# A change to a kernel

A Trainium2 kernel in raw Bass for eight cores. Each change is traced through the code before it is run; then its result is given, and at the end why.

## The inputs

From the reference program:

~~~python
D_MODEL = 1024
BATCH = 8
SEQ = 4096
DEPTH = 2
D_MIX = D_MODEL
D_A = D_MIX // 2
D_B = D_MIX - D_A
CHUNK = 128
H_A = 4
HD_A = D_A // H_A
H_B = 4
HD_B = D_B // H_B
CONV_W = 31
D_FF = 4 * D_MODEL
IN_COLS = 2 * D_A + 2 * D_B
EPS = 1e-6
def setup_inputs(seed: int = 0) -> dict:
    key = jax.random.key(seed)
    ks = jax.random.split(key, 20)
    f32 = jnp.float32
    nrm = lambda k, shape, scale: jax.random.normal(k, shape, f32) * scale
    return {
        "x": jax.random.normal(ks[0], (BATCH, SEQ, D_MODEL), f32),
        "norm1_g": 1.0 + nrm(ks[1], (DEPTH, D_MODEL), 0.05),
        "w_in": nrm(ks[2], (DEPTH, D_MODEL, IN_COLS), D_MODEL ** -0.5),
        "sgu_ln_g": 1.0 + nrm(ks[3], (DEPTH, D_A), 0.05),
        "sgu_ln_b": nrm(ks[4], (DEPTH, D_A), 0.02),
        "sgu_w": nrm(ks[5], (DEPTH, H_A, CHUNK, CHUNK), CHUNK ** -0.5),
        "sgu_b": 1.0 + nrm(ks[6], (DEPTH, H_A, CHUNK), 0.1),
        "conv_w": nrm(ks[7], (DEPTH, CONV_W, D_B), CONV_W ** -0.5),
        "conv_b": nrm(ks[8], (DEPTH, D_B), 0.02),
        "conv_ln_g": 1.0 + nrm(ks[9], (DEPTH, D_B), 0.05),
        "conv_ln_b": nrm(ks[10], (DEPTH, D_B), 0.02),
        "w_out": nrm(ks[11], (DEPTH, D_MIX, D_MODEL), D_MIX ** -0.5),
        "norm2_g": 1.0 + nrm(ks[12], (DEPTH, D_MODEL), 0.05),
        "w_ff1": nrm(ks[13], (DEPTH, D_MODEL, D_FF), D_MODEL ** -0.5),
        "w_ff2": nrm(ks[14], (DEPTH, D_FF, D_MODEL), D_FF ** -0.5),
        "final_g": 1.0 + nrm(ks[15], (D_MODEL,), 0.05),
    }
~~~

## The kernel

This version passes the check below. Parts that the changes do not touch are left out, as marked.

~~~python
import numpy as np
from contextlib import ExitStack
import concourse.bass as bass
import concourse.mybir as mybir
from concourse.bass_utils import run_bass_kernel_spmd
F32 = mybir.dt.float32
BF16 = mybir.dt.bfloat16
AF = mybir.ActivationFunctionType
ALU = mybir.AluOpType
AX = mybir.AxisListType
D = 1024
T = 4096
NL = 2
TP = 2048
NPAIR = T // TP
NSTEP = NPAIR * NL
NT = TP // 512
DFF = 4096
EPS = 1e-6
NSLOT = 5
NREQ = 40
KW = 31
PH = 8
CH = 16
GA = 128 // CH
NM = TP // PH
NQ = (KW - 1 + PH - 1) // PH + 1
HALO = NQ - 1
NS = NQ * PH
O_G1, O_G2, O_GF, O_SLG, O_SLB, O_CB, O_CG, O_CBE = 0, 16, 32, 40, 48, 56, 120, 184
NPV = 248
T_WS, T_BIAS = 0, 1024
NPT = 2048
NTAP = 64 * NS
class Events:
    def __init__(self, nc, stack, noted, strict):
        self.nc, self.stack, self.noted, self.strict = nc, stack, noted, strict
        self.sems, self.count = {}, {}
    def sem(self, name):
        if name not in self.sems:
            self.sems[name] = self.stack.enter_context(self.nc.semaphore("s_" + name))
        return self.sems[name]
    def up(self, name, *key, by=1):
        self.count[name] = self.count.get(name, 0) + by
        self.noted[(name,) + key] = self.count[name]
        return self.sem(name), by
    def at(self, name, *key):
        v = self.noted[(name,) + key] if self.strict else self.noted.get((name,) + key, 1)
        return self.sem(name), v
class Engine:
    def __init__(self, e):
        self.e, self.seen = e, {}
    def wait_ge(self, sem, value):
        if self.seen.get(sem.name, 0) < value:
            self.e.wait_ge(sem, value)
            self.seen[sem.name] = value
def build_pass(noted, place, strict):
    nc = bass.Bass("TRN2", target_bir_lowering=False)
    xT = nc.dram_tensor("xT", [D, T], F32, kind="ExternalInput").ap()
    w_in = nc.dram_tensor("w_in", [2 * D, 2048], F32, kind="ExternalInput").ap()
    w_out = nc.dram_tensor("w_out", [2 * D, D], F32, kind="ExternalInput").ap()
    w_ff1 = nc.dram_tensor("w_ff1", [2 * D, DFF], F32, kind="ExternalInput").ap()
    w_ff2 = nc.dram_tensor("w_ff2", [2 * DFF, D], F32, kind="ExternalInput").ap()
    pv_d = nc.dram_tensor("pv", [128, NPV], F32, kind="ExternalInput").ap()
    pt_d = nc.dram_tensor("pt", [128, NPT], F32, kind="ExternalInput").ap()
    tp_d = nc.dram_tensor("tp", [128, NTAP], F32, kind="ExternalInput").ap()
    outT = nc.dram_tensor("outT", [D, T], F32, kind="ExternalOutput").ap()
    xsd = nc.dram_tensor("xsd", [D, TP], F32, kind="Internal").ap()
    tapd = nc.dram_tensor("tapd", [8, 128, 5120], BF16, kind="Internal").ap()
    wmd = nc.dram_tensor("wmd", [128, 1024], BF16, kind="Internal").ap()
    spd = nc.dram_tensor("spd", [4, 128, TP], BF16, kind="Internal").ap()
    gad = nc.dram_tensor("gad", [4, 128, TP], BF16, kind="Internal").ap()
    st = ExitStack()
    sb = lambda name, shape, dt: st.enter_context(nc.sbuf_tensor(name, shape, dt))
    XR = sb("X", [128, 3, 8, 512], F32)
    H = sb("H", [128, 8, TP], BF16)
    U = sb("U", [128, 4, TP], BF16)
    VF = sb("VF", [128, 16, 512], BF16)
    GPC = sb("GP", [128, 4, GA, HALO + NM], BF16)
    W = sb("W", [128, NSLOT, 8, 512], BF16)
    RT = sb("RT", [128, 4, 512], F32)
    NSD = sb("NSD", [128, 2, 512], F32)
    SQN = sb("SQN", [128, 8, 512], BF16)
    TAIL = sb("TAIL", [128, 2, 4, GA, HALO], BF16)
    PV = sb("PV", [128, NPV], F32)
    TAPS = sb("TAPS", [128, 64, NS], BF16)
    MASK = sb("MASK", [128, CH], BF16)
    WM = sb("WM", [128, 8, 128], BF16)
    ADD = sb("ADD", [128, 8, 128], F32)
    ONESB = sb("ONESB", [128, 128], BF16)
    ONESJ = sb("ONESJ", [128, 128], BF16)
    NEGJ = sb("NEGJ", [128, 128], BF16)
    CBS = sb("CBS", [128, 8], F32)
    CBC = sb("CBC", [128, 64], F32)
    ST = sb("ST", [128, 16, 6], F32)
    MV = sb("MV", [128, 16, 2], F32)
    SDV = sb("SDV", [128, 16], F32)
    RV = sb("RV", [128, 16], F32)
    EPSC = sb("EPSC", [128, 1], F32)
    PSA = st.enter_context(nc.psum_tensor("ps", [128, 4096], F32))
    ev = Events(nc, st, noted, strict)
    up, at = ev.up, ev.at
    def bank(b, n=1):
        return PSA[:, b * 512:(b + n) * 512]
    tsl = lambda t: slice(t * 512, (t + 1) * 512)
    pvc = lambda off, i: PV[:, off + i: off + i + 1]
    VN = VF
    Fb = VF[:].rearrange("p (t h) c -> p t h c", t=2)
    VF_f32 = VF[:].rearrange("p a b -> p (a b)").bitcast(F32)
    PT = VF_f32[:, 0:NPT]
    NJF = VF_f32[:, NPT:NPT + 128]
    WMN = VF[:].rearrange("p a b -> p (a b)")[:, 2 * NPT + 256:2 * NPT + 256 + 1024]
    RTB = RT[:].rearrange("p a b -> p (a b)").bitcast(BF16)
    ug = lambda t, h: RTB[:, ((4 * t + h) % 8) * 512:((4 * t + h) % 8 + 1) * 512]
    GV = SQN[:].rearrange("p a b -> p (a b)").bitcast(F32)
    def gv(n):
        return RT[:, n % 4, :] if n // 4 % 2 == 0 else GV[:, (n % 4) * 512:(n % 4 + 1) * 512]
    cview = lambda gi: GPC[:, gi, :, :].rearrange("p a m -> p (a m)")[:, 0:TP]
    chunked = lambda ap: ap.rearrange("p (n j c) -> p n j c", j=PH, n=4)
    def phased(ap, t):
        return ap.rearrange("p (j n c) -> p n j c", j=PH, c=16)[:, 4 * t:4 * t + 4, :, :]
    even = lambda s: 1 - s % 2
    xs = lambda s, t: (even(s), 1 - even(s), 2, even(s))[t]
# ... lines 124 to 132 left out
    def relu_no(s, q, t, hc):
        return (((s * 2 + t // 2) * 4 + q) * 2 + t % 2) * 8 + hc
    def gate_order(s):
        if s == 0:
            return ([(t, gi) for t in range(2) for gi in range(4)] + [(2, 0), (2, 1), (2, 2), (3, 0), (3, 1), (3, 2)],
                    [(2, 3), (3, 3)], [])
        return ([(0, 0), (1, 0), (2, 0), (0, 1), (1, 1), (2, 1), (3, 0), (3, 1), (0, 2), (1, 2), (2, 2)],
                [(3, 2), (0, 3), (1, 3)], [(2, 3), (3, 3)])
# ... lines 141 to 143 left out
    slot = lambda r: r % NSLOT
    R_VAL, R_GATE, R_V, R_U = 0, 1, 2, 3
    r_wo = lambda t, og: (4 if t < 2 else 22) + og
    r_w1 = lambda t, q, k: (6 if t < 2 else 24) + 4 * q + k
    r_w2 = lambda t, q, k: (8 if t < 2 else 26) + 4 * q + k
    def slot_left(s, r):
        if r < 4:
            return (("ps_val", s, *gates(s)[-1]), ("ps_gate", s, *gates(s)[-1]), ("ps_v", s, 15), ("ps_u", s, 3, 3))[r]
        b, k = divmod(r - 4, 18)
        t = 2 * b + 1
        if k < 2:
            return ("ps_wo", s, t, 4 * k + 3)
        q, k = divmod(k - 2, 4)
        return ("ps_ff1", s, q, t, 4 * k + 3) if k < 2 else ("ps_ff2", s, q, t, 4 * (k - 2) + 3)
    def slot_free(s, r):
        g = NREQ * s + r - NSLOT
        return slot_left(*divmod(g, NREQ)) if g >= 0 else None
    def norm_x(kind, s, t, dc):
        if kind == "n2":
            return ("xo", s, t, dc)
        if kind == "nf":
            return ("xf", s, 3, t, dc)
        if s % 2 == 1:
            return ("xf", s - 1, 3, t, dc)
        return ("xl%d_%d" % (t, dc),) if s == 0 else ("nl%d" % (dc // 4), s, t)
    def norm_in(kind, s, t, dc):
        if kind == "n1":
            k = xs(s - 1, t) if s % 2 == 1 else xfirst(s, t)
        else:
            k = xs(s, t)
        return XR[:, k, dc, :]
    def sq_buf(kind, s, dc):
        if kind == "n1" and s == 0:
            return SQN[:, dc, :]
        if dc < 6:
            return GV[:, (0, 1, 2, 1, 2, 1)[dc] * 512:][:, 0:512]
        return SQN[:, 4 if dc == 6 else 7, :]
    norm_left = lambda kind, s, t: ("fin", s, t, 7) if kind == "nf" else ("h", kind, s, t, 7)
    carried = lambda s, t: ("n1", s + 1, t) if s % 2 == 0 else ("nf", s, t)
    last_before_v = lambda s: ("nf", s - 1, 3) if s == 2 else ("n1", s, 3)
    def tensor_program():
        pe = Engine(nc.tensor)
        mm = nc.tensor.matmul
        emptied_by = {}
        turn = {"banks": [0], "i": 0}
        used = []
        norms = []
        def banks(*bs):
            turn["banks"], turn["i"] = bs, 0
        def low_banks():
            banks(*[b for b in range(4) if b not in used], *[b for b in used if b < 4])
        def take(ps_event, emptied, b=None):
            if b is None:
                b = turn["banks"][turn["i"] % len(turn["banks"])]
                turn["i"] += 1
            if b in emptied_by:
                pe.wait_ge(*at(*emptied_by[b]))
            emptied_by[b] = emptied
            if b in used:
                used.remove(b)
            used.append(b)
            place[ps_event] = b
            return b
        def norm_sum(kind, s, t):
            place["norm_no", kind, s, t] = len(norms)
            place["norm", len(norms)] = (kind, s, t)
            norms.append((kind, s, t))
            b = take(("ps_ss", kind, s, t), ("ln", kind, s, t))
            if kind == "n1" and s == 0:
                for dc in range(8):
                    pe.wait_ge(*at("sq", kind, s, t, dc))
                    ins = mm(bank(b), lhsT=ONESB[:], rhs=SQN[:, dc, :], start=(dc == 0), stop=(dc == 7))
            else:
                pe.wait_ge(*at("sq_sum", kind, s, t, 5))
                mm(bank(b), lhsT=ONESB[:], rhs=SQN[:, 6, :], start=True, stop=False)
                for dc in (6, 7):
                    pe.wait_ge(*at("sq", kind, s, t, dc))
                    ins = mm(bank(b), lhsT=ONESB[:], rhs=sq_buf(kind, s, dc), start=False, stop=(dc == 7))
            ins.then_inc(*up("ps_ss", kind, s, t))
        def weight_ready(s, r, quarter=None):
            if s == 0 and r < 2:
                pe.wait_ge(*at("wq%d_%d" % (r, quarter // 2)))
            else:
                pe.wait_ge(*at("w%d" % slot(r), s, r))
        def glu(s, t, gi):
            for nm, r, done in (("ps_gate", R_GATE, ("sig", s, t, gi)), ("ps_val", R_VAL, ("glu", s, t, gi))):
                b = take((nm, s, t, gi), done)
                weight_ready(s, r, gi)
                for dc in range(8):
                    pe.wait_ge(*at("h", "n1", s, t, dc))
                    ins = mm(bank(b), lhsT=W[:, slot(r), dc, gi * 128:(gi + 1) * 128], rhs=H[:, dc, tsl(t)],
                             start=(dc == 0), stop=(dc == 7))
                ins.then_inc(*up(nm, s, t, gi))
        def conv(s, gi):
            for k in range(4):
                take(("ps_conv", s, gi, k), ("cev", s, gi, 2 * k + 1), 4 + k)
            pe.wait_ge(*at("gp_in%d" % gi, s))
            pe.wait_ge(*at("gp_halo", s))
            taps = taps_of(s, gi)
            for a in range(GA):
                if s < 2:
                    pe.wait_ge(*at("tap_dve" if (s, gi) == (0, 0) else "tap_pool", s, gi, a // 4))
                else:
                    pe.wait_ge(*at("tl%d" % gi, s))
                o = bank(4 + a // 2)[:, (a % 2) * NM:(a % 2 + 1) * NM]
                for q in range(NQ):
                    ins = mm(o, lhsT=taps[:, (a * NQ + q) * 128:(a * NQ + q + 1) * 128], rhs=GPC[:, gi, a, HALO - q:HALO - q + NM],
                             start=(q == 0), stop=(q == NQ - 1))
            ins.then_inc(*up("ps_conv", s, gi))
        def center(s, gi):
            b = take(("ps_mean", s, gi), ("mean", s, gi))
            pe.wait_ge(*at("cs", s, gi))
            mm(bank(b)[:, 0:NM], lhsT=NEGJ[:], rhs=cs_of(s, gi), start=True, stop=True).then_inc(*up("ps_mean", s, gi))
        def var(s, gi):
            b = take(("ps_var", s, gi), ("cln", s, gi))
            pe.wait_ge(*at("csq", s, gi))
            for a in range(GA):
                ins = mm(bank(b)[:, 0:NM], lhsT=ONESJ[:], rhs=csq_of(s, gi)[:, a * NM:(a + 1) * NM], start=(a == 0), stop=(a == GA - 1))
            ins.then_inc(*up("ps_var", s, gi))
        def v(s, n):
            b = take(("ps_v", s, n), ("gv", s, n))
            weight_ready(s, R_V)
            for dc in range(8):
                pe.wait_ge(*at("h", "n1", s, n // 4, dc))
                ins = mm(bank(b), lhsT=H[:, dc, n * 128:(n + 1) * 128], rhs=W[:, slot(R_V), dc, :], start=(dc == 0), stop=(dc == 7))
            ins.then_inc(*up("ps_v", s, n))
        def u(s, t, h):
            b = take(("ps_u", s, t, h), ("u", s, t, h))
            weight_ready(s, R_U)
            for dc in range(8):
                ins = mm(bank(b), lhsT=W[:, slot(R_U), dc, h * 128:(h + 1) * 128], rhs=H[:, dc, tsl(t)],
                         start=(dc == 0), stop=(dc == 7))
            ins.then_inc(*up("ps_u", s, t, h))
        def sgu(s, h, cg):
            b = take(("ps_sgu", s, h, cg), ("sgb", s, h, cg))
            pe.wait_ge(*at("wm"))
            for i in range(4):
                pe.wait_ge(*at("vn", s, cg * 4 + i))
                ins = mm(bank(b)[:, i * 128:(i + 1) * 128], lhsT=VN[:, cg * 4 + i, h * 128:(h + 1) * 128],
                         rhs=WM[:, (s % 2) * 4 + h, :], start=True, stop=True)
            ins.then_inc(*up("ps_sgu", s, h, cg))
        def wout(s, t, dco, b, kcs, first=True, last=True):
            r = r_wo(t, dco // 4)
            weight_ready(s, r)
            for kc in kcs:
                if kc < 4:
                    pe.wait_ge(*at("mix_a", s, t, kc))
                    rhs = U[:, kc, tsl(t)]
                else:
                    pe.wait_ge(*at("gt_in%d" % (kc - 4), s))
                    rhs = phased(cview(kc - 4), t)
                ins = mm(bank(b), lhsT=W[:, slot(r), kc, (dco % 4) * 128:(dco % 4 + 1) * 128], rhs=rhs,
                         start=(first and kc == kcs[0]), stop=(last and kc == kcs[-1]))
            if last:
                ins.then_inc(*up("ps_wo", s, t, dco))
        def ff1(s, q, t, hc):
            r = r_w1(t, q, hc // 4)
            b = take(("ps_ff1", s, q, t, hc), ("f", s, q, t, hc))
            weight_ready(s, r)
            for dc in range(8):
                pe.wait_ge(*at("h", "n2", s, t, dc))
                ins = mm(bank(b), lhsT=W[:, slot(r), dc, (hc % 4) * 128:(hc % 4 + 1) * 128], rhs=H[:, dc, tsl(t)],
                         start=(dc == 0), stop=(dc == 7))
            ins.then_inc(*up("ps_ff1", s, q, t, hc))
        def ff2(s, q, t, dco):
            r = r_w2(t, q, dco // 4)
            b = take(("ps_ff2", s, q, t, dco), ("xf", s, q, t, dco))
            weight_ready(s, r)
            for hc in range(8):
                pe.wait_ge(*at("f", s, q, t, hc))
                ins = mm(bank(b), lhsT=W[:, slot(r), hc, (dco % 4) * 128:(dco % 4 + 1) * 128], rhs=Fb[:, t % 2, hc, :],
                         start=(hc == 0), stop=(hc == 7))
            ins.then_inc(*up("ps_ff2", s, q, t, dco))
        banks(0, 1, 2, 3, 4, 5, 6, 7)
        pe.wait_ge(*at("const", "onesb"))
        norm_sum("n1", 0, 0)
        for s in range(NSTEP):
            first, second, third = gate_order(s)
            for i, (t, gi) in enumerate(first):
                if i == len(first) - 3:
                    low_banks()
                glu(s, t, gi)
                if s == 0 and i in first_sums:
                    norm_sum("n1", 0, first_sums[i])
                if s > 0 and i == 0:
                    norm_sum(*carried(s - 1, 3))
            if s == 0:
                pe.wait_ge(*at("const", "cbs"))
                b = take(("ps_cb",), ("const", "cbc"))
                mm(bank(b)[:, 0:8], lhsT=NJF, rhs=CBS[:], start=True, stop=True).then_inc(*up("ps_cb"))
            conv(s, 0)
            for i, (t, gi) in enumerate(second):
# ... lines 336 to 350 left out
            if s == 0:
                pe.wait_ge(*at("wm"))
                for l in range(2):
                    b = take(("ps_ws", l), ("const", "add%d" % l))
                    mm(bank(b), lhsT=ONESB[:], rhs=WM[:, l * 4:l * 4 + 4, :].rearrange("p a t -> p (a t)"),
                       start=True, stop=True).then_inc(*up("ps_ws", l))
            for n in range(4, 12):
                v(s, n)
# ... lines 359 to 376 left out
            for blk in range(2):
# ... lines 378 to 406 left out
                    for dco in range(8):
                        ff2(s, q, tb, dco)
                        if s == 1 and blk == 1 and dco == 0:
                            norm_sum("n1", 2, q)
                for hc in range(8):
                    ff1(s, 3, ta, hc)
                for dco in range(8):
                    ff2(s, 3, ta, dco)
                for hc in range(8):
                    ff1(s, 3, tb, hc)
                    if hc == 1:
                        norm_sum(*carried(s, ta))
                for dco in range(8):
                    ff2(s, 3, tb, dco)
                    if s == 1 and blk == 1 and dco == 5:
                        norm_sum("n1", 2, 3)
        norm_sum("nf", NSTEP - 1, 3)
    def vector_program():
        dve = Engine(nc.vector)
        vec = nc.vector
        def h_op(kind, s, t, dc):
            dve.wait_ge(*at("rstd", kind, s, t))
            dve.wait_ge(*at(*norm_x(kind, s, t, dc)))
            out, x, ns = H[:, dc, tsl(t)], norm_in(kind, s, t, dc), NSD[:, place["norm_no", kind, s, t] % 2, :]
            if kind == "n2":
                dve.wait_ge(*at("ps_v", s, 4 * t + 3))
                dve.wait_ge(*at("ps_u", s, t, 3))
            elif s > 0:
                dve.wait_ge(*at("ps_ff1", s - 1, 3, t, 7))
            vec.scalar_tensor_tensor(out=out, in0=x, scalar=pvc(O_G1 if kind == "n1" else O_G2, (s % 2) * 8 + dc), in1=ns,
                                     op0=ALU.mult, op1=ALU.mult).then_inc(*up("h", kind, s, t, dc))
        def final_op(s, t, dc):
            dve.wait_ge(*at("rstd", "nf", s, t))
            dve.wait_ge(*at("xf", s, 3, t, dc))
            no = place["norm_no", "nf", s, t]
            x = norm_in("nf", s, t, dc)
            vec.scalar_tensor_tensor(out=x, in0=x, scalar=pvc(O_GF, dc), in1=NSD[:, no % 2, :],
                                     op0=ALU.mult, op1=ALU.mult).then_inc(*up("fin", s, t, dc))
        def carry_op(s, t, dc):
            if s % 2 == 0:
                h_op("n1", s + 1, t, dc)
            else:
                final_op(s, t, dc)
        def glu(s, t, gi):
            dve.wait_ge(*at("sig", s, t, gi))
            dve.wait_ge(*at("ps_val", s, t, gi))
            if s > 0:
                dve.wait_ge(*at("ps_wo", s - 1, 3, 7))
            vec.tensor_tensor(out=phased(U[:, gi, :], t), in0=chunked(bank(place["ps_val", s, t, gi])),
                              in1=chunked(RT[:, gate_no(s, t, gi) % 4, :]), op=ALU.mult).then_inc(*up("glu", s, t, gi))
        def halo(s):
            if s > 0:
                dve.wait_ge(*at("ps_wo", s - 1, 3, 7))
            out = GPC[:, :, :, 0:HALO]
            if s < 2:
                ins = vec.memset(out, 0.0)
            else:
                dve.wait_ge(*at("tail", s - 2, 3))
                ins = vec.tensor_copy(out=out, in_=TAIL[:, s % 2])
            ins.then_inc(*up("gp_halo", s))
        def reduce(s, gi):
            dve.wait_ge(*at("ps_conv", s, gi))
            if gi >= 2:
                dve.wait_ge(*at("ps_mean", s, gi - 2))
            vec.tensor_reduce(out=cs_of(s, gi), in_=bank(4, 4).rearrange("p (a m) -> p m a", a=GA), op=ALU.add,
                              axis=AX.X).then_inc(*up("cs", s, gi))
            if s < 2:
                dve.wait_ge(*at("gp_in%d" % gi, s))
                vec.tensor_copy(out=TAIL[:, s % 2, gi], in_=GPC[:, gi, :, NM:NM + HALO]).then_inc(*up("tail", s, gi))
        def evac(s, gi):
            dve.wait_ge(*at("mean", s, gi))
# ... lines 478 to 493 left out
        def norm_c(s, gi):
            c3 = cc(gi).rearrange("p (a m) -> p a m", a=GA)
            dve.wait_ge(*at("crs", s, gi))
            dve.wait_ge(*at("csq", s, gi))
            vec.tensor_tensor(out=c3, in0=c3, in1=mean_of(s, gi).unsqueeze(1).to_broadcast([128, GA, NM]), op=ALU.mult
                              ).then_inc(*up("cn", s, gi))
        def v_stat(s, n):
            dve.wait_ge(*at("gv", s, n))
            vec.bn_stats(out=ST[:, n, :], in_=gv(n)).then_inc(*up("st", s, n))
            dve.wait_ge(*at("st", s, n))
            if s > 0:
                dve.wait_ge(*at("sdv", s - 1, n // 4))
            vec.bn_aggr(out=MV[:, n, :], in_=ST[:, n, :]).then_inc(*up("mv", s, n))
        def v_norm(s, n):
            dve.wait_ge(*at("rv", s, n // 4))
            if s > 0:
                dve.wait_ge(*at("ps_ff2", s - 1, 3, 3, 7))
            else:
                dve.wait_ge(*at("const", "add1"))
                dve.wait_ge(*at("wm_out"))
            vec.tensor_scalar(out=VN[:, n, :], in0=gv(n), scalar1=MV[:, n, 0:1], scalar2=RV[:, n:n + 1],
                              op0=ALU.subtract, op1=ALU.mult).then_inc(*up("vn", s, n))
        def sgu(s, h, cg):
            lh = (s % 2) * 4 + h
            dve.wait_ge(*at("ps_sgu", s, h, cg))
            dve.wait_ge(*at("sp_out%d" % h, s))
            vec.scalar_tensor_tensor(
                out=U[:, h, tsl(cg)].rearrange("p (i c) -> p i c", i=4),
                in0=bank(place["ps_sgu", s, h, cg]).rearrange("p (i c) -> p i c", i=4), scalar=pvc(O_SLG, lh),
                in1=ADD[:, lh, :].unsqueeze(1).to_broadcast([128, 4, 128]),
                op0=ALU.mult, op1=ALU.add).then_inc(*up("sgb", s, h, cg))
        def mix(s, t, h):
            dve.wait_ge(*at("u", s, t, h))
            dve.wait_ge(*at("sgb", s, h, t))
            a = U[:, h, tsl(t)]
            vec.tensor_tensor(out=a, in0=a, in1=ug(t, h), op=ALU.mult).then_inc(*up("mix_a", s, t, h))
        def tap_build(s):
            if s == 0:
                dve.wait_ge(*at("h", "n1", 0, 1, 7))
            dve.wait_ge(*at("taps"))
            dve.wait_ge(*at("mask"))
            for k in range(2):
                emit_taps(vec, s, 0, k).then_inc(*up("tap_dve", s, 0, k))
        def wout(s, t, dco):
            dve.wait_ge(*at("ps_wo", s, t, dco))
            dve.wait_ge(*at("rl%d_%d" % (t, dco // 4), s))
            x = XR[:, xs(s, t), dco, :]
            vec.tensor_tensor(out=x, in0=bank(place["ps_wo", s, t, dco]), in1=x, op=ALU.add).then_inc(*up("xo", s, t, dco))
        def ff1(s, q, t, hc):
            dve.wait_ge(*at("relu", s, q, t, hc))
            if q > 0:
                dve.wait_ge(*at("ps_ff2", s, q - 1, t, 7))
            elif t >= 2:
                dve.wait_ge(*at("ps_ff2", s, 3, t - 2, 7))
            else:
                dve.wait_ge(*at("ps_sgu", s, 3, 3))
            vec.tensor_tensor(out=Fb[:, t % 2, hc, :], in0=bank(place["ps_ff1", s, q, t, hc]), in1=RT[:, relu_no(s, q, t, hc) % 4, :],
                              op=ALU.mult).then_inc(*up("f", s, q, t, hc))
        def ff2(s, q, t, dco):
            dve.wait_ge(*at("ps_ff2", s, q, t, dco))
            if q > 0:
                dve.wait_ge(*at("xf", s, q - 1, t, dco))
            else:
                dve.wait_ge(*at("sq", "n2", s, t, dco))
                dve.wait_ge(*at("xo", s, t, dco))
            x = XR[:, xs(s, t), dco, :]
            vec.tensor_tensor(out=x, in0=bank(place["ps_ff2", s, q, t, dco]), in1=x, op=ALU.add).then_inc(*up("xf", s, q, t, dco))
# ... lines 561 to 563 left out
        for dc in range(8):
            h_op("n1", 0, 0, dc)
        for s in range(NSTEP):
# ... lines 567 to 650 left out
            for blk in range(2):
# ... lines 652 to 675 left out
                            h_op("n1", 2, q, dco)
                for hc in range(8):
                    ff1(s, 3, ta, hc)
                for dco in range(8):
                    ff2(s, 3, ta, dco)
                    if s == 1 and blk == 1:
                        h_op("n1", 2, 2, dco)
                for hc in range(8):
                    ff1(s, 3, tb, hc)
                    if 2 <= hc < 6:
                        carry_op(s, ta, 2 * hc - 4)
                        carry_op(s, ta, 2 * hc - 3)
                for dco in range(8):
                    ff2(s, 3, tb, dco)
        for dc in range(8):
            final_op(NSTEP - 1, 3, dc)
    def scalar_program():
        act = Engine(nc.scalar)
        activation = nc.scalar.activation
        def sq(kind, s, t, dc):
            act.wait_ge(*at(*norm_x(kind, s, t, dc)))
            no = place["norm_no", kind, s, t]
            if no > 0:
                act.wait_ge(*at("ps_ss", *place["norm", no - 1]))
            if kind == "n2" and t == 0:
                act.wait_ge(*at("vn", s, 15))
            if (kind, s) != ("n1", 0) and dc >= 3:
                act.wait_ge(*at("sq_sum", kind, s, t, min(dc, 6) - 2))
            activation(out=sq_buf(kind, s, dc), in_=norm_in(kind, s, t, dc), func=AF.Square).then_inc(*up("sq", kind, s, t, dc))
        def rstd(kind, s, t):
            no = place["norm_no", kind, s, t]
            ns = NSD[:, no % 2, :]
            act.wait_ge(*at("ps_ss", kind, s, t))
            if no > 1:
                act.wait_ge(*at(*norm_left(*place["norm", no - 2])))
            activation(out=ns, in_=bank(place["ps_ss", kind, s, t]), func=AF.Ln, bias=EPSC[:], scale=1.0 / D
                       ).then_inc(*up("ln", kind, s, t))
            act.wait_ge(*at("ln", kind, s, t))
            activation(out=ns, in_=ns, func=AF.Exp, scale=-0.5).then_inc(*up("rstd", kind, s, t))
        def squares(kind, s, t):
            for dc in range(8):
                sq(kind, s, t, dc)
        def sigmoid(s, t, gi):
            i = gate_no(s, t, gi)
            act.wait_ge(*at("ps_gate", s, t, gi))
            if i >= 4:
                act.wait_ge(*at("glu", s, *gates(s)[i - 4]))
            elif s > 0:
                act.wait_ge(*at("f", s - 1, 3, 3, 7))
            activation(out=RT[:, i % 4, :], in_=bank(place["ps_gate", s, t, gi]), func=AF.Sigmoid
                       ).then_inc(*up("sig", s, t, gi))
        def mean(s, gi):
            act.wait_ge(*at("ps_mean", s, gi))
            if gi >= 2:
                act.wait_ge(*at("cn", s, gi - 2))
            activation(out=mean_of(s, gi), in_=bank(place["ps_mean", s, gi])[:, 0:NM], func=AF.Identity
                       ).then_inc(*up("mean", s, gi))
        def square(s, gi):
            act.wait_ge(*at("cev", s, gi, GA - 1))
            if gi >= 2:
                act.wait_ge(*at("ps_var", s, gi - 2))
            activation(out=csq_of(s, gi), in_=cc(gi), func=AF.Square).then_inc(*up("csq", s, gi))
        def var_ln(s, gi):
            act.wait_ge(*at("ps_var", s, gi))
            activation(out=mean_of(s, gi), in_=bank(place["ps_var", s, gi])[:, 0:NM], func=AF.Ln, bias=EPSC[:], scale=1.0 / 128.0
                       ).then_inc(*up("cln", s, gi))
        def var_exp(s, gi):
            act.wait_ge(*at("cln", s, gi))
            activation(out=mean_of(s, gi), in_=mean_of(s, gi), func=AF.Exp, scale=-0.5).then_inc(*up("crs", s, gi))
        def v_ln(s, g):
            ts = slice(4 * g, 4 * g + 4)
            act.wait_ge(*at("mv", s, 4 * g + 3))
            activation(out=SDV[:, ts], in_=MV[:, ts, 1], func=AF.Ln, bias=EPSC[:], scale=1.0).then_inc(*up("sdv", s, g))
        def v_exp(s, g):
            ts = slice(4 * g, 4 * g + 4)
            act.wait_ge(*at("sdv", s, g))
            if s > 0:
                act.wait_ge(*at("vn", s - 1, 4 * g + 3))
            activation(out=RV[:, ts], in_=SDV[:, ts], func=AF.Exp, scale=-0.5).then_inc(*up("rv", s, g))
        def silu(s, gi):
            act.wait_ge(*at("cn", s, gi))
# ... lines 757 to 764 left out
        def v(s, n):
            act.wait_ge(*at("ps_v", s, n))
            if n >= 8:
                act.wait_ge(*at("vn", s, n - 8))
            elif n >= 4:
                act.wait_ge(*at("ps_ss", *last_before_v(s)))
            else:
                act.wait_ge(*at("glu", s, *gates(s)[-1]))
            activation(out=gv(n), in_=bank(place["ps_v", s, n]), func=AF.Gelu).then_inc(*up("gv", s, n))
        def u(s, t, h):
            act.wait_ge(*at("ps_u", s, t, h))
            if t < 2:
                act.wait_ge(*at("vn", s, 11))
            else:
                act.wait_ge(*at("mix_a", s, t - 2, h))
            activation(out=ug(t, h), in_=bank(place["ps_u", s, t, h]), func=AF.Gelu).then_inc(*up("u", s, t, h))
# ... lines 781 to 795 left out
        for s in range(NSTEP):
# ... lines 797 to 862 left out
            for blk in range(2):
# ... lines 864 to 877 left out
                        squares("n1", 2, q)
                        rstd("n1", 2, q)
                for hc in range(8):
                    relu(s, 3, ta, hc)
                squares(*carried(s, ta))
                for hc in range(8):
                    relu(s, 3, tb, hc)
                    if hc == 1:
                        rstd(*carried(s, ta))
                if s == 1 and blk == 1:
                    squares("n1", 2, 3)
                    rstd("n1", 2, 3)
                squares(*carried(s, tb))
        rstd("nf", NSTEP - 1, 3)
    def emit_taps(engine, s, gi, k):
        lg = ((s % 2) * 4 + gi) * GA
        return engine.tensor_tensor(
            out=taps_of(s, gi)[:, k * 2560:(k + 1) * 2560].rearrange("p (q c j) -> p q c j", c=CH, j=PH),
            in0=TAPS[:, lg + 4 * k:lg + 4 * k + 4, :].rearrange("p a (q j) -> p (a q) j", j=PH).unsqueeze(2).to_broadcast([128, 20, CH, PH]),
            in1=MASK[:].unsqueeze(1).unsqueeze(3).to_broadcast([128, 20, CH, PH]), op=ALU.mult)
    def gpsimd_program():
        pool = Engine(nc.gpsimd)
        gp = nc.gpsimd
        def fill(s, r):
            l, free = s % 2, slot_free(s, r)
            if r < 4:
                cg = {0: 2, 1: 3, 2: 1, 3: 0}[r]
                src = w_in[l * D:(l + 1) * D, cg * 512:(cg + 1) * 512]
            else:
                k = (r - 4) % 18
                if k < 2:
                    src = w_out[l * D:(l + 1) * D, k * 512:(k + 1) * 512]
                else:
                    q, k = divmod(k - 2, 4)
                    if k < 2:
                        src = w_ff1[l * D:(l + 1) * D, q * 1024 + k * 512:q * 1024 + (k + 1) * 512]
                    else:
                        src = w_ff2[l * DFF + q * 1024:l * DFF + (q + 1) * 1024, (k - 2) * 512:(k - 1) * 512]
            if free:
                pool.wait_ge(*at(*free))
            gp.dma_start(out=W[:, slot(r), :, :], in_=src.rearrange("(kc p) c -> p kc c", p=128)
                         ).then_inc(*up("w%d" % slot(r), s, r, by=16))
        def fill_halves():
            for q in range(2):
                for r, cg in ((1, 3), (0, 2)):
                    src = w_in[0:D, cg * 512 + q * 256:cg * 512 + (q + 1) * 256].rearrange("(kc p) c -> p kc c", p=128)
                    gp.dma_start(out=W[:, r, :, q * 256:(q + 1) * 256], in_=src).then_inc(*up("wq%d_%d" % (r, q), by=16))
        def add_squares(kind, s, t):
            acc = GV[:, 0:512]
            for dc in range(1, 6):
                pool.wait_ge(*at("sq", kind, s, t, dc))
                if dc > 1:
                    pool.wait_ge(*at("sq_sum", kind, s, t, dc - 1))
                gp.tensor_tensor(out=acc if dc < 5 else SQN[:, 6, :], in0=acc, in1=sq_buf(kind, s, dc), op=ALU.add
                                 ).then_inc(*up("sq_sum", kind, s, t, dc))
        def tap_build(s, gi):
            if gi >= 2:
                pool.wait_ge(*at("ps_conv", s, gi - 2))
                pool.wait_ge(*at("tap_kept%d" % (gi - 2), s))
            elif s == 0:
                pool.wait_ge(*at("h", "n1", 0, 3, 7))
            else:
                for hf in range(2):
                    pool.wait_ge(*at("xs%d_%d" % ((1, 3)[gi], hf), 0))
                pool.wait_ge(*at("h", "n1", 1, (1, 3)[gi], 7))
            pool.wait_ge(*at("taps"))
            pool.wait_ge(*at("mask"))
            for k in range(2):
                emit_taps(gp, s, gi, k).then_inc(*up("tap_pool", s, gi, k))
        fill_halves()
        gp.memset(MASK[:], 1.0).then_inc(*up("mask0", 0))
        pool.wait_ge(*at("mask0", 0))
        gp.affine_select(out=MASK[:], in_=MASK[:], pattern=[[-PH, CH]], compare_op=ALU.is_ge, fill=0.0, base=0,
                         channel_multiplier=1).then_inc(*up("mask0", 1))
        pool.wait_ge(*at("mask0", 1))
        gp.affine_select(out=MASK[:], in_=MASK[:], pattern=[[PH, CH]], compare_op=ALU.is_ge, fill=0.0, base=PH - 1,
                         channel_multiplier=-1).then_inc(*up("mask"))
        pool.wait_ge(*at("xl1_7"))
        gp.dma_start(out=TAPS[:].rearrange("p a s -> p (a s)"), in_=tp_d).then_inc(*up("taps", by=16))
        gp.memset(ONESJ[:], 0.0).then_inc(*up("onesj", 0))
        for k in range(CH):
            pool.wait_ge(*at("onesj", k))
            oj = ONESJ[:].rearrange("p (c j) -> p c j", j=PH)
            gp.affine_select(out=oj, in_=oj, pattern=[[0, CH], [-1, PH]], compare_op=ALU.not_equal, fill=1.0, base=-PH * k,
                             channel_multiplier=1).then_inc(*up("onesj", k + 1))
        pool.wait_ge(*at("xl2_7"))
        fill(0, R_V)
        pool.wait_ge(*at("xl3_7"))
        fill(0, R_U)
        fill(0, 4)
        pool.wait_ge(*at("pt"))
        ws = PT[:, T_WS:T_WS + 1024].rearrange("p (a j m) -> p a j m", a=8, j=PH)
        gp.affine_select(out=WMN.rearrange("p (a j m) -> p a j m", a=8, j=PH), in_=ws, pattern=[[0, 8], [1, PH], [PH, 16]],
# ... lines 971 to 983 left out
                        add_squares("n2", freed, ta)
                    if left == r_wo(tb, 1):
                        add_squares("n2", freed, tb)
                    if left == r_w1(tb, 3, 0):
                        add_squares(*carried(freed, ta))
                    if left == r_w2(tb, 3, 1):
                        add_squares(*carried(freed, tb))
                    for q in range(4):
                        if freed == 1 and tb == 3 and left == r_w2(tb, q, 0):
                            add_squares("n1", 2, q)
                fill(s, r)
        add_squares("nf", NSTEP - 1, 2)
        add_squares("nf", NSTEP - 1, 3)
    def sync_program():
        sp = Engine(nc.sync)
        dma = nc.sync.dma_start
        by_dc = lambda ap: ap.rearrange("(dc p) t -> p dc t", p=128)
        def x_cols(s, t):
            return slice((s // 2) * TP + t * 512, (s // 2) * TP + (t + 1) * 512)
        def x_first(t):
            for dc in range(8):
                if t == 3:
                    sp.wait_ge(*at("h", "n1", 0, 0, dc))
                dma(out=XR[:, xfirst(0, t), dc, :], in_=xT[dc * 128:(dc + 1) * 128, x_cols(0, t)]
                    ).then_inc(*up("xl%d_%d" % (t, dc), by=16))
        def x_next(t):
            for hf in range(2):
                sp.wait_ge(*(at("out1_%d" % hf, 1) if t == 0 else at("h", "n1", 2, t - 1, 4 * hf + 3)))
                dma(out=XR[:, 1, 4 * hf:4 * hf + 4, :], in_=by_dc(xT)[:, 4 * hf:4 * hf + 4, x_cols(2, t)]
                    ).then_inc(*up("nl%d" % hf, 2, t, by=16))
        def x_residual(s, t):
            src = by_dc(xT)[:, :, x_cols(s, t)] if s % 2 == 0 else by_dc(xsd)[:, :, tsl(t)]
            if t < 2:
                sp.wait_ge(*at("cn", s, 2 + t))
                if s < 2:
                    sp.wait_ge(*at("tap_kept%d" % (2 + t), s))
            elif t == 2:
                sp.wait_ge(*at("silu", s, 2))
                sp.wait_ge(*at("silu", s, 3))
            elif s % 2 == 0:
                sp.wait_ge(*at("h", "n1", s + 1, 0, 7))
            for hf in range(2):
                if t == 3:
                    sp.wait_ge(*at("xs0_%d" % hf if s % 2 == 0 else "out0_%d" % hf, s))
                dma(out=XR[:, xs(s, t), 4 * hf:4 * hf + 4, :], in_=src[:, 4 * hf:4 * hf + 4, :]
                    ).then_inc(*up("rl%d_%d" % (t, hf), s, by=16))
        def x_keep(s, t):
            for hf in range(2):
                sp.wait_ge(*at("xf", s, 3, t, 4 * hf + 3))
                dma(out=by_dc(xsd)[:, 4 * hf:4 * hf + 4, tsl(t)], in_=XR[:, xs(s, t), 4 * hf:4 * hf + 4, :]
                    ).then_inc(*up("xs%d_%d" % (t, hf), s, by=16))
        def store(s, t):
            for hf in range(2):
                sp.wait_ge(*at("fin", s, t, 4 * hf + 3))
                dma(out=by_dc(outT)[:, 4 * hf:4 * hf + 4, x_cols(s, t)], in_=XR[:, xs(s, t), 4 * hf:4 * hf + 4, :]
                    ).then_inc(*up("out%d_%d" % (t, hf), s, by=16))
        def spread_out(s, gi):
            sp.wait_ge(*at("glu", s, 3, gi))
            if s > 0:
                sp.wait_ge(*at("gp_in%d" % gi, s - 1))
            dma(out=spd[gi], in_=U[:, gi, :]).then_inc(*up("sp_out%d" % gi, s, by=16))
        def by_partition(t):
            return t.rearrange("(a c) (j m) -> (c j) a m", a=GA, j=PH)
        def spread_in(s, gi):
            sp.wait_ge(*at("sp_out%d" % gi, s))
            if s > 0:
                sp.wait_ge(*at("ps_wo", s - 1, 3, 7))
            dma(out=GPC[:, gi, :, HALO:HALO + NM], in_=by_partition(spd[gi])).then_inc(*up("gp_in%d" % gi, s, by=16))
        def gather_out(s, gi):
            sp.wait_ge(*at("silu", s, gi))
            if s > 0:
                sp.wait_ge(*at("gt_in%d" % gi, s - 1))
            dma(out=by_partition(gad[gi]), in_=GPC[:, gi, :, HALO:HALO + NM]).then_inc(*up("gt_out%d" % gi, s, by=16))
        def gather_in(s, gi):
            sp.wait_ge(*at("gt_out%d" % gi, s))
            dma(out=cview(gi), in_=gad[gi]).then_inc(*up("gt_in%d" % gi, s, by=16))
        def tap_keep(s, gi):
            if s < 2:
                for k in range(2):
                    sp.wait_ge(*at("tap_dve" if (s, gi) == (0, 0) else "tap_pool", s, gi, k))
                dma(out=tapd[s * 4 + gi], in_=taps_of(s, gi)).then_inc(*up("tap_kept%d" % gi, s, by=16))
# ... lines 1065 to 1080 left out
        dma(out=PV[:], in_=pv_d).then_inc(*up("pv", by=16))
# ... lines 1082 to 1087 left out
        x_first(3)
        dma(out=PT, in_=pt_d).then_inc(*up("pt", by=16))
        sp.wait_ge(*at("wmn"))
        dma(out=wmd, in_=WMN).then_inc(*up("wm_out", by=16))
        sp.wait_ge(*at("wm_out"))
        for j in range(PH):
            dma(out=WM[16 * j:16 * j + 16].rearrange("p a t -> p (a t)"), in_=wmd.rearrange("(m j) c -> j m c", j=PH)[j]
                ).then_inc(*up("wm", by=16))
        for s in range(NSTEP):
            l = s % 2
# ... lines 1098 to 1131 left out
                x_keep(s, 1)
                if s == 2:
                    tap_load(3, 0)
                x_keep(s, 2)
            else:
                store(s, 0)
                x_residual(s, 3)
                store(s, 1)
                if s == 1:
                    for t in range(4):
                        x_next(t)
                store(s, 2)
        store(NSTEP - 1, 3)
        for s in (1, 3):
            for t in range(4):
                for hf in range(2):
                    sp.wait_ge(*at("out%d_%d" % (t, hf), s))
    with nc.allow_low_precision(reason="sums of eight f32 values, rounded once to the matmul's bf16"):
        tensor_program()
        vector_program()
        scalar_program()
        gpsimd_program()
        sync_program()
    st.close()
    return nc, st
def build_program():
    noted, place = {}, {}
    build_pass(noted, place, False)
    return build_pass(noted, place, True)
def prep_shared(inp):
# ... lines 1162 to 1168 left out
    def per_channel(a):
        return np.repeat(f(a).reshape(64, CH).T, PH, axis=0)
# ... lines 1171 to 1173 left out
    def position(a):
        return np.ascontiguousarray(a.reshape(a.shape[:-1] + (16, PH)).swapaxes(-1, -2)).reshape(a.shape)
# ... lines 1176 to 1191 left out
_CACHE = {}
def kernel(**inputs):
    x = np.asarray(inputs["x"], dtype=np.float32)
    B = x.shape[0]
# ... lines 1196 to 1211 left out
~~~

## The check

Each version is built for the chip and then run in the instruction-level simulator with its race detector on. The run must end, and the outputs must be finite and agree with the reference within bounds. A version can fail by a data race, a semaphore race, a deadlock, NaN or inf, wrong values, a read of memory that it has not written, or a refusal by the build. The simulator fills memory that was never written with NaN and refuses most reads of bytes that still belong to an earlier tile.

## Change 1, to the kernel above

~~~diff
--- before.py
+++ after.py
@@ -175,9 +175,13 @@
     def sq_buf(kind, s, dc):
         if kind == "n1" and s == 0:
             return SQN[:, dc, :]
-        if dc < 6:
-            return GV[:, (0, 1, 2, 1, 2, 1)[dc] * 512:][:, 0:512]
-        return SQN[:, 4 if dc == 6 else 7, :]
+        if dc < 7:
+            return GV[:, (0, 1, 2, 1, 2, 1, 2)[dc] * 512:][:, 0:512]
+        return SQN[:, 7, :]
+    LAST = NSTEP - 1
+    hsl = lambda hf: slice(hf * 256, (hf + 1) * 256)
+    last_x = lambda dc, hf: XR[:, xs(LAST, 3), dc, hsl(hf)]
+    last_ps = lambda hf, dc: bank(place["ps_ff2", "last", hf, dc // 2 * 2])[:, hsl(dc % 2)]
     norm_left = lambda kind, s, t: ("fin", s, t, 7) if kind == "nf" else ("h", kind, s, t, 7)
     carried = lambda s, t: ("n1", s + 1, t) if s % 2 == 0 else ("nf", s, t)
     last_before_v = lambda s: ("nf", s - 1, 3) if s == 2 else ("n1", s, 3)
@@ -214,11 +218,10 @@
                     pe.wait_ge(*at("sq", kind, s, t, dc))
                     ins = mm(bank(b), lhsT=ONESB[:], rhs=SQN[:, dc, :], start=(dc == 0), stop=(dc == 7))
             else:
-                pe.wait_ge(*at("sq_sum", kind, s, t, 5))
+                pe.wait_ge(*at("sq_sum", kind, s, t, 6))
                 mm(bank(b), lhsT=ONESB[:], rhs=SQN[:, 6, :], start=True, stop=False)
-                for dc in (6, 7):
-                    pe.wait_ge(*at("sq", kind, s, t, dc))
-                    ins = mm(bank(b), lhsT=ONESB[:], rhs=sq_buf(kind, s, dc), start=False, stop=(dc == 7))
+                pe.wait_ge(*at("sq", kind, s, t, 7))
+                ins = mm(bank(b), lhsT=ONESB[:], rhs=SQN[:, 7, :], start=False, stop=True)
             ins.then_inc(*up("ps_ss", kind, s, t))
         def weight_ready(s, r, quarter=None):
             if s == 0 and r < 2:
@@ -314,6 +317,23 @@
                 ins = mm(bank(b), lhsT=W[:, slot(r), hc, (dco % 4) * 128:(dco % 4 + 1) * 128], rhs=Fb[:, t % 2, hc, :],
                          start=(hc == 0), stop=(hc == 7))
             ins.then_inc(*up("ps_ff2", s, q, t, dco))
+        def last_half(hf, dco):
+            if dco % 2 == 0:
+                take(("ps_ff2", "last", hf, dco), ("xf", "last", hf, dco // 2))
+            r = r_w2(3, 3, dco // 4)
+            weight_ready(LAST, r)
+            for hc in range(8):
+                pe.wait_ge(*at("f", LAST, 3, 3, hc))
+                ins = mm(last_ps(hf, dco), lhsT=W[:, slot(r), hc, (dco % 4) * 128:(dco % 4 + 1) * 128], rhs=Fb[:, 1, hc, hsl(hf)],
+                         start=(hc == 0), stop=(hc == 7))
+            ins.then_inc(*up("ps_ff2", "last", hf, dco))
+        def last_sum(hf):
+            b = take(("ps_ss", "last", hf), ("ln", "last", hf))
+            o = bank(b)[:, 0:256]
+            pe.wait_ge(*at("sq_sum", "last", hf, 6))
+            mm(o, lhsT=ONESB[:], rhs=SQN[:, 6, hsl(hf)], start=True, stop=False)
+            pe.wait_ge(*at("sq", "last", hf, 7))
+            mm(o, lhsT=ONESB[:], rhs=SQN[:, 7, hsl(hf)], start=False, stop=True).then_inc(*up("ps_ss", "last", hf))
         banks(0, 1, 2, 3, 4, 5, 6, 7)
         pe.wait_ge(*at("const", "onesb"))
         norm_sum("n1", 0, 0)
@@ -416,11 +436,20 @@
                     ff1(s, 3, tb, hc)
                     if hc == 1:
                         norm_sum(*carried(s, ta))
+                if s == LAST and blk == 1:
+                    continue
                 for dco in range(8):
                     ff2(s, 3, tb, dco)
                     if s == 1 and blk == 1 and dco == 5:
                         norm_sum("n1", 2, 3)
-        norm_sum("nf", NSTEP - 1, 3)
+        place["norm_no", "nf", LAST, 3] = len(norms)
+        for dco in range(8):
+            last_half(0, dco)
+        for dco in range(8):
+            last_half(1, dco)
+            if dco == 2:
+                last_sum(0)
+        last_sum(1)
     def vector_program():
         dve = Engine(nc.vector)
         vec = nc.vector
@@ -442,6 +471,18 @@
             x = norm_in("nf", s, t, dc)
             vec.scalar_tensor_tensor(out=x, in0=x, scalar=pvc(O_GF, dc), in1=NSD[:, no % 2, :],
                                      op0=ALU.mult, op1=ALU.mult).then_inc(*up("fin", s, t, dc))
+        def last_two(hf, k):
+            dve.wait_ge(*at("ps_ff2", "last", hf, 2 * k + 1))
+            dve.wait_ge(*at("xf", LAST, 2, 3, 2 * k + 1))
+            x = XR[:, xs(LAST, 3), 2 * k:2 * k + 2, hsl(hf)]
+            vec.tensor_tensor(out=x, in0=bank(place["ps_ff2", "last", hf, 2 * k]).rearrange("p (d t) -> p d t", d=2), in1=x, op=ALU.add
+                              ).then_inc(*up("xf", "last", hf, k))
+        def last_final(hf, dc):
+            dve.wait_ge(*at("rstd", "last", hf))
+            dve.wait_ge(*at("xf", "last", hf, dc // 2))
+            x = last_x(dc, hf)
+            vec.scalar_tensor_tensor(out=x, in0=x, scalar=pvc(O_GF, dc), in1=NSD[:, place["norm_no", "nf", LAST, 3] % 2, hsl(hf)],
+                                     op0=ALU.mult, op1=ALU.mult).then_inc(*up("fin", "last", hf, dc))
         def carry_op(s, t, dc):
             if s % 2 == 0:
                 h_op("n1", s + 1, t, dc)
@@ -685,10 +726,23 @@
                     if 2 <= hc < 6:
                         carry_op(s, ta, 2 * hc - 4)
                         carry_op(s, ta, 2 * hc - 3)
+                if s == LAST and blk == 1:
+                    continue
                 for dco in range(8):
                     ff2(s, 3, tb, dco)
+        for k in range(4):
+            last_two(0, k)
+        for k in range(4):
+            last_two(1, k)
+            if k == 1:
+                last_final(0, 0)
+            elif k > 1:
+                last_final(0, 2 * k - 3)
+                last_final(0, 2 * k - 2)
+        for dc in range(5, 8):
+            last_final(0, dc)
         for dc in range(8):
-            final_op(NSTEP - 1, 3, dc)
+            last_final(1, dc)
     def scalar_program():
         act = Engine(nc.scalar)
         activation = nc.scalar.activation
@@ -699,8 +753,8 @@
                 act.wait_ge(*at("ps_ss", *place["norm", no - 1]))
             if kind == "n2" and t == 0:
                 act.wait_ge(*at("vn", s, 15))
-            if (kind, s) != ("n1", 0) and dc >= 3:
-                act.wait_ge(*at("sq_sum", kind, s, t, min(dc, 6) - 2))
+            if (kind, s) != ("n1", 0) and 3 <= dc < 7:
+                act.wait_ge(*at("sq_sum", kind, s, t, dc - 2))
             activation(out=sq_buf(kind, s, dc), in_=norm_in(kind, s, t, dc), func=AF.Square).then_inc(*up("sq", kind, s, t, dc))
         def rstd(kind, s, t):
             no = place["norm_no", kind, s, t]
@@ -712,6 +766,20 @@
                        ).then_inc(*up("ln", kind, s, t))
             act.wait_ge(*at("ln", kind, s, t))
             activation(out=ns, in_=ns, func=AF.Exp, scale=-0.5).then_inc(*up("rstd", kind, s, t))
+        def sq_last(hf, dc):
+            act.wait_ge(*at("xf", "last", hf, dc // 2))
+            act.wait_ge(*at("ps_ss", "nf", LAST, 2))
+            if 3 <= dc < 7:
+                act.wait_ge(*at("sq_sum", "last", hf, dc - 2))
+            activation(out=sq_buf("nf", LAST, dc)[:, hsl(hf)], in_=last_x(dc, hf), func=AF.Square).then_inc(*up("sq", "last", hf, dc))
+        def rstd_last(hf):
+            ns = NSD[:, place["norm_no", "nf", LAST, 3] % 2, hsl(hf)]
+            act.wait_ge(*at("ps_ss", "last", hf))
+            act.wait_ge(*at(*norm_left(*place["norm", place["norm_no", "nf", LAST, 3] - 2])))
+            activation(out=ns, in_=bank(place["ps_ss", "last", hf])[:, 0:256], func=AF.Ln, bias=EPSC[:], scale=1.0 / D
+                       ).then_inc(*up("ln", "last", hf))
+            act.wait_ge(*at("ln", "last", hf))
+            activation(out=ns, in_=ns, func=AF.Exp, scale=-0.5).then_inc(*up("rstd", "last", hf))
         def squares(kind, s, t):
             for dc in range(8):
                 sq(kind, s, t, dc)
@@ -887,8 +955,15 @@
                 if s == 1 and blk == 1:
                     squares("n1", 2, 3)
                     rstd("n1", 2, 3)
-                squares(*carried(s, tb))
-        rstd("nf", NSTEP - 1, 3)
+                if s < LAST or blk == 0:
+                    squares(*carried(s, tb))
+        for dc in range(8):
+            sq_last(0, dc)
+        for dc in range(8):
+            sq_last(1, dc)
+            if dc == 2:
+                rstd_last(0)
+        rstd_last(1)
     def emit_taps(engine, s, gi, k):
         lg = ((s % 2) * 4 + gi) * GA
         return engine.tensor_tensor(
@@ -924,11 +999,11 @@
                     gp.dma_start(out=W[:, r, :, q * 256:(q + 1) * 256], in_=src).then_inc(*up("wq%d_%d" % (r, q), by=16))
         def add_squares(kind, s, t):
             acc = GV[:, 0:512]
-            for dc in range(1, 6):
+            for dc in range(1, 7):
                 pool.wait_ge(*at("sq", kind, s, t, dc))
                 if dc > 1:
                     pool.wait_ge(*at("sq_sum", kind, s, t, dc - 1))
-                gp.tensor_tensor(out=acc if dc < 5 else SQN[:, 6, :], in0=acc, in1=sq_buf(kind, s, dc), op=ALU.add
+                gp.tensor_tensor(out=acc if dc < 6 else SQN[:, 6, :], in0=acc, in1=sq_buf(kind, s, dc), op=ALU.add
                                  ).then_inc(*up("sq_sum", kind, s, t, dc))
         def tap_build(s, gi):
             if gi >= 2:
@@ -993,7 +1068,14 @@
                             add_squares("n1", 2, q)
                 fill(s, r)
         add_squares("nf", NSTEP - 1, 2)
-        add_squares("nf", NSTEP - 1, 3)
+        for hf in range(2):
+            acc = GV[:, hsl(hf)]
+            for dc in range(1, 7):
+                pool.wait_ge(*at("sq", "last", hf, dc))
+                if dc > 1:
+                    pool.wait_ge(*at("sq_sum", "last", hf, dc - 1))
+                gp.tensor_tensor(out=acc if dc < 6 else SQN[:, 6, hsl(hf)], in0=acc, in1=sq_buf("nf", LAST, dc)[:, hsl(hf)], op=ALU.add
+                                 ).then_inc(*up("sq_sum", "last", hf, dc))
     def sync_program():
         sp = Engine(nc.sync)
         dma = nc.sync.dma_start
@@ -1141,11 +1223,17 @@
                     for t in range(4):
                         x_next(t)
                 store(s, 2)
-        store(NSTEP - 1, 3)
+        for hf in range(2):
+            for k in range(4):
+                sp.wait_ge(*at("fin", "last", hf, 2 * k + 1))
+                t0 = (LAST // 2) * TP + 3 * 512 + hf * 256
+                dma(out=by_dc(outT)[:, 2 * k:2 * k + 2, t0:t0 + 256], in_=XR[:, xs(LAST, 3), 2 * k:2 * k + 2, hsl(hf)]
+                    ).then_inc(*up("out3_0", LAST, hf, k, by=16))
         for s in (1, 3):
-            for t in range(4):
+            for t in range(4 if s == 1 else 3):
                 for hf in range(2):
                     sp.wait_ge(*at("out%d_%d" % (t, hf), s))
+        sp.wait_ge(*at("out3_0", LAST, 1, 3))
     with nc.allow_low_precision(reason="sums of eight f32 values, rounded once to the matmul's bf16"):
         tensor_program()
         vector_program()
~~~

### Trace

1. The diff, hunk by hunk.
- `sq_buf`: the square of dc 6 moves from bf16 `SQN[:, 4]` to GV block 2. `LAST`, `hsl`, `last_x` and `last_ps` are new.
- `norm_sum`: waits `sq_sum` 6, then two matmuls, on SQN 6 and SQN 7.
- PE: `last_half` and `last_sum` do step 3, t=3, q=3 in column halves of 256. The ff2 loop and `norm_sum("nf", 3, 3)` go.
- DVE: `last_two` and `last_final` replace `ff2(3,3,3,·)` and `final_op(3,3,·)`.
- ACT: the `sq` wait changes; `sq_last` and `rstd_last` replace the last `squares` and `rstd`.
- Pool: `add_squares` runs to dc 6; the last one is done by halves.
- SP: eight stores on `out3_0`, and a changed final wait.

2. Ordinary norms. GV is SQN seen as f32: block 0 is SQN 0-1, block 1 is 2-3, block 2 is 4-5, block 3 is 6-7. Squares dc 0..6 go to blocks 0,1,2,1,2,1,2. ACT waits `sq_sum` dc-2 for dc 3..6.
- dc 3 (block 1) waits sum 1, which read dc 1 there.
- dc 4 (block 2) waits sum 2; dc 5 (block 1) waits sum 3.
- dc 6 (block 2) waits sum 4, the reader of dc 4.

Pool sums dc 1..5 into block 0, and dc 6 writes `SQN[:, 6, :]`. Each add waits the previous sum. No buffer is overwritten early.

3. Does dc 7, now without a `sq_sum` wait, overwrite anything live? It writes SQN 7 only, read only by the previous norm's second matmul. `act.wait_ge(*at("ps_ss", *place["norm", no - 1]))` covers that. Pool's write of SQN 6 follows `sq` 1, which ACT issued after the same wait. Pool's read of block 2 at dc 6 ends before `ps_ss`, since PE waits `sq_sum` 6. So the next norm's dc 0, 1 and 2 are covered, and so is `v(n)` for n 4..7, which waits `ps_ss` of `last_before_v`. For n2 at t=0 the wait on `vn` 15 protects block 3.

4. Can Pool's longer wait (`sq` 6 instead of 5) stall weight fills and close a cycle? For n2, `sq` 6 needs `xo` dco 6, whose weight request `r_wo(t, 1)` also serves dco 5. For carried norms dco 6 uses `r_w2(t, 3, 1)`, as dco 5 does. For `("n1", 2, q)`, `nl1` covers dc 4..7. No further fill is needed. Some Pool triggers are left out, but the printed ones leave it no new fill to wait for.

5. Tensor tail. `continue` at s=3, blk=1 skips only the ff2 loop, the last thing in the printed body. `last_half(0,0)` takes a bank; dco 0 fills columns 0:256 and dco 1 columns 256:512. Does dco 1's `start` damage dco 0? The Trainium skill, on PSUM, says `first_mm` clears bits over the bank and not data; dco 0's group has already ended, so its sums stay. Each output is 256 f32 within one bank.

DVE reads the bank only after `("ps_ff2","last",hf,2k+1)`, which follows both halves. The same skill page says matmuls complete in program order. Thus no engine touches the bank while PE writes its second half.

6. Bank reuse. The takes after f of the last ff1 are four for hf 0, two for hf 1, one sum, two for hf 1, one sum. `emptied` is `("xf","last",hf,dco//2)`, which DVE raises after reading both halves, or `("ln","last",hf)`. Bank lists in the left-out lines do not matter for safety, because `take` waits on the recorded event.

Could `last_sum(0)`, issued between dco 2 and dco 3, wait on the half-filled bank? Only if the rotation had a single bank; the block's `banks` setting is left out, and the printed multi-bank lists point elsewhere. Otherwise its bank's emptying event is already reachable.

7. Cycle check around the tail. DVE runs `last_two(0,0..3)`, `last_two(1,0)`, `last_two(1,1)`, then `last_final(0,0)`, which needs `rstd` 0. ACT issues `rstd_last(0)` after `sq_last(1,2)`, needing `("xf","last",1,1)`, hence PE dco 3. DVE has that before `last_final(0,0)`. PE's `last_sum(0)` needs `sq_sum` 6 and `sq` 7 of half 0, both issued earlier. PE's later takes may wait `ln` of half 0, which needs nothing beyond PE dco 3. Pool does all of hf 0 then hf 1; `sq_last(1,3)` waits sum 1 of hf 1, which needs only squares 0 and 1. It unwinds.

8. Last squares. Half 0 and half 1 use disjoint columns of every GV block and of SQN 6 and 7. Reuse within a half follows step 2. The first `sq_last` waits `ps_ss` of `("nf", LAST, 2)`; that norm was summed at hc 1 of the final ff1, the last `norm_sum` call, so it is no-1. `place["norm_no","nf",LAST,3] = len(norms)` therefore gives the next number, and the NSD slot's former user is no-2, awaited through `norm_left`. Both Ln and Exp use the half, with a wait between.

9. In-place x. `last_two` writes `XR[:, slot, 2k:2k+2, half]` after `xf` of q=2, dco 2k+1; DVE raised 2k earlier on the same counter. in0 is PSUM, in1 SBUF, both [128,2,256], so only one PSUM input. `last_final(hf,dc)` overwrites x after `rstd` hf, which follows all eight squares of that half. The DVE order for half 0 is 0; 1,2; 3,4; 5,6,7: each once. RAW on DVE is covered by its `xf` wait.

10. Removed names. Do printed lines still wait on `("fin",3,3,·)`, `("xf",3,3,3,·)` or `("ps_ff2",3,3,3,·)`? The largest `slot_free` group is 159-5=154, step 3 request 34, a q=2 slot. Other uses refer to an earlier step, have t below 3, or stand behind the `s < LAST` guard or the `continue`. `store(NSTEP - 1, 3)` is gone, and the final loop stops at t=2 for s=3. None remains in printed lines; `evac` and `tap_load` are partly left out.

11. Stores. Each waits `fin` 2k+1, raised after 2k. All eight add 16 to `out3_0`; if s=1 used 16, the last value is 144. The Trainium skill on DMA warns that DMAs sharing a semaphore make an intermediate count ambiguous. The wait is the full total, so every one has landed. What of the loop's s=1 wait for 16? Step 1's t=3 x lies in slot 0, which `x_residual(2, 1)` reloads; the ordering of that reload lies in left-out SP lines. If SP waited there, `seen` drops the later wait. A wait remaining here would be the residual risk, though it only serves the end and is followed by 144. The output columns t0 to t0+255 match the x half.

12. The forecast is a pass. The riskiest new access is the square of dc 6 into GV block 2, closed by its wait on `sq_sum` 4 and by PE's wait on `sq_sum` 6. Next comes the shared bank of two ff2 halves, closed by the wait on 2k+1. What stays open is the unseen bank list and the s=1 wait on `out3_0`.

Verdict before the run: it passes the check (chance of passing: 88 in 100).

### Result

The version passed the check. It also gave the right result on a Trainium2 chip.

## Why change 1 passed

A near version failed with a data race:

~~~text
PsumBankConflict: PSUM bank conflict (core 0): DVE READ(ps) and the earlier PE WRITE(ps) both use PSUM bank 7, partitions 0-31, and nothing orders them: the earlier instruction is PE instruction #12361 and engine DVE is only synchronized with PE instructions through #12353.
Prior Instruction I-14699 :  PE Matmult out=[dt.float32@ps_set+3840:[[4096, 128], [1, 256]]] in=[dt.bfloat16@VF_set+7680:[[8192, 128], [1, 256]], dt.bfloat16@W_set+16000:[[20480, 128], [1, 128]]] start_tensor_calc=False stop_tensor_calc=True tile_size=(128, 128) tile_position=(0, 0)  update:S[s_ps_ff2]++1
[cut]
~~~

From that version to this one (the hunks that bear on the fault; 3 others are left out):

~~~diff
--- before.py
+++ after.py
@@ -472,12 +472,13 @@
             vec.scalar_tensor_tensor(out=x, in0=x, scalar=pvc(O_GF, dc), in1=NSD[:, no % 2, :],
                                      op0=ALU.mult, op1=ALU.mult).then_inc(*up("fin", s, t, dc))
-        def last_half(hf, dco):
-            dve.wait_ge(*at("ps_ff2", "last", hf, dco))
-            dve.wait_ge(*at("xf", LAST, 2, 3, dco))
-            x = last_x(dco, hf)
-            vec.tensor_tensor(out=x, in0=last_ps(hf, dco), in1=x, op=ALU.add).then_inc(*up("xf", "last", hf, dco))
+        def last_two(hf, k):
+            dve.wait_ge(*at("ps_ff2", "last", hf, 2 * k + 1))
+            dve.wait_ge(*at("xf", LAST, 2, 3, 2 * k + 1))
+            x = XR[:, xs(LAST, 3), 2 * k:2 * k + 2, hsl(hf)]
+            vec.tensor_tensor(out=x, in0=bank(place["ps_ff2", "last", hf, 2 * k]).rearrange("p (d t) -> p d t", d=2), in1=x, op=ALU.add
+                              ).then_inc(*up("xf", "last", hf, k))
         def last_final(hf, dc):
             dve.wait_ge(*at("rstd", "last", hf))
-            dve.wait_ge(*at("xf", "last", hf, dc))
+            dve.wait_ge(*at("xf", "last", hf, dc // 2))
             x = last_x(dc, hf)
             vec.scalar_tensor_tensor(out=x, in0=x, scalar=pvc(O_GF, dc), in1=NSD[:, place["norm_no", "nf", LAST, 3] % 2, hsl(hf)],
~~~

The place most likely to break is the shared bank of two ff2 halves. `last_ps` puts even `dco` in columns 0:256 and odd `dco` in 256:512 of one bank, so PE still writes that bank after the even half is finished. `last_two` keeps it right: `dve.wait_ge(*at("ps_ff2", "last", hf, 2 * k + 1))` holds DVE until the odd half's last matmul, and one instruction then reads both halves. `take` passes the bank on only after `("xf", "last", hf, dco // 2)`.

The near version's DVE waited on `("ps_ff2", "last", hf, dco)` and read only its own half. At even `dco` the next eight matmuls into the same bank were unordered with that read. The message fits: the PE write is at `ps_set+3840`, which is 7*512+256, the second half of bank 7. It is #12361, the group's stopping matmul, while DVE is synchronized only through #12353, eight earlier, likely the even half's last matmul.

The deciding rule comes from the Trainium skill's PSUM page and the message: two engines may not be unordered on one bank and quadrant, even at disjoint columns. The page gives `PSUM_COLLISION` and wrong reads for it on trn2; no chip run of the near version is shown.

The trace in hindsight. The forecast was right. Step 5 decided it, with "DVE reads the bank only after" the odd half's event; step 6 added that the bank is released after both halves are read. No step's conclusion is false, but step 3's "read only by the previous norm's second matmul" is too narrow: SQN 7 is also part of GV block 3, which `gv(7)` and `gv(15)` use, and that step's own last sentence covers `gv(15)`. Recounted: bank columns, group 154 as step 3 request 34, the final 144, and the `last_final` order all agree. Step 6 rested on an unseen `banks` list, step 4 on unseen Pool triggers and step 11 on unseen SP lines, each said so. The pass settles these for the simulator: no deadlock arose in the bank rotation or the fills, and no race was reported on `out3_0`. The chip gave the right result in the run reported.

To carry over. When two matmul groups are packed into one PSUM bank and quadrant and PE does not wait for the reader between them, check that the reader waits for the last group written to that bank, not only for the columns it reads.
